# A change to a kernel

A Trainium2 kernel in Tile for eight cores. Each change is traced through the code before it is run; then its result is given, and at the end why.

## The inputs

From the reference program:

~~~python
D_MODEL = 1024
BATCH = 1
SEQ = 512
DEPTH = 2
GRID_W = 64
CTX_LEN = 256
HEAD_DIM = 64
N_Q_HEADS = 8
N_KV_HEADS = 2
Q_PER_KV = N_Q_HEADS // N_KV_HEADS
ATTN_WIDTH = N_Q_HEADS * HEAD_DIM
KV_WIDTH = N_KV_HEADS * HEAD_DIM
WINDOW = 128
BLOCK = 128
ROPE_BASE = 10000.0
POOL_WINDOWS = (2, 4, 8, 16)
POOL_GROUP = 64
POOL_WIDTH = POOL_GROUP * len(POOL_WINDOWS)
CONV_WIDTH = 256
CONV_K = 31
N_BRANCH = 3
SPLIT_POOL = POOL_WIDTH
SPLIT_Q = SPLIT_POOL + ATTN_WIDTH
SPLIT_K = SPLIT_Q + KV_WIDTH
SPLIT_V = SPLIT_K + KV_WIDTH
SPLIT_CONV = SPLIT_V + 2 * CONV_WIDTH
IN_WIDTH = SPLIT_CONV + N_BRANCH * D_MODEL
D_FF = 4 * D_MODEL
ALPHA = (2 * DEPTH) ** 0.25
BETA = (8 * DEPTH) ** -0.25
LN_EPS = 1e-5
NEG = -1e30
kernel_name = "hybrid_pool_swa_conformer_deepnorm_dit"
_drawn_inputs = setup_float32
def setup_float32(seed: int = 0) -> dict:
    key = jax.random.key(0)
    ks = jax.random.split(key, 32)
    f = jnp.float32
    D = D_MODEL
    def nrm(k, shape, s):
        return jax.random.normal(k, shape, f) * s
    return {
        "x": nrm(ks[0], (BATCH, SEQ, D), 1.0),
        "c": nrm(ks[1], (BATCH, D), 1.0),
        "ctx": nrm(ks[2], (BATCH, CTX_LEN, D), 1.0),
        "c_ctx": nrm(ks[3], (D,), 1.0),
        "w_mod": nrm(ks[4], (DEPTH, D, 6 * D), 0.5 * D ** -0.5),
        "b_mod": nrm(ks[5], (DEPTH, 6 * D), 0.02),
        "w_in": nrm(ks[6], (DEPTH, D, IN_WIDTH), D ** -0.5),
        "b_in": nrm(ks[7], (DEPTH, IN_WIDTH), 0.02),
        "pool_w": nrm(ks[8], (DEPTH, len(POOL_WINDOWS), POOL_GROUP, POOL_GROUP), POOL_GROUP ** -0.5),
        "pool_scale": 1.0 + nrm(ks[9], (DEPTH, POOL_WIDTH), 0.02),
        "w_pool_out": nrm(ks[10], (DEPTH, POOL_WIDTH, D), POOL_WIDTH ** -0.5),
        "attn_sink": nrm(ks[11], (DEPTH, N_Q_HEADS), 0.5),
        "w_attn_out": nrm(ks[12], (DEPTH, ATTN_WIDTH, D), ATTN_WIDTH ** -0.5),
        "conv_w": nrm(ks[13], (DEPTH, CONV_K, CONV_WIDTH), CONV_K ** -0.5),
        "conv_b": nrm(ks[14], (DEPTH, CONV_WIDTH), 0.02),
        "conv_ln_g": 1.0 + nrm(ks[15], (DEPTH, CONV_WIDTH), 0.02),
        "conv_ln_b": nrm(ks[16], (DEPTH, CONV_WIDTH), 0.02),
        "w_conv_out": nrm(ks[17], (DEPTH, CONV_WIDTH, D), CONV_WIDTH ** -0.5),
        "w_out": nrm(ks[18], (DEPTH, D, D), BETA * D ** -0.5),
        "ln1_g": 1.0 + nrm(ks[19], (DEPTH, D), 0.02),
        "ln1_b": nrm(ks[20], (DEPTH, D), 0.02),
        "w_mlp1": nrm(ks[21], (DEPTH, D, D_FF), D ** -0.5),
        "b_mlp1": nrm(ks[22], (DEPTH, D_FF), 0.02),
        "w_mlp2": nrm(ks[23], (DEPTH, D_FF, D), BETA * D_FF ** -0.5),
        "b_mlp2": nrm(ks[24], (DEPTH, D), 0.02),
        "ln2_g": 1.0 + nrm(ks[25], (DEPTH, D), 0.02),
        "ln2_b": nrm(ks[26], (DEPTH, D), 0.02),
    }
def setup_float32(seed=0):
    import zlib
    import numpy as np
    out = dict(_drawn_inputs(seed))
    spreads = {}
    factors = {'ctx': 8.0,
     'c_ctx': 4.197,
     'b_mod': 3.352,
     'b_in': 8.0,
     'pool_scale': 8.0,
     'attn_sink': 8.0,
     'w_attn_out': 2.76,
     'conv_b': 8.0,
     'conv_ln_g': 8.0,
     'conv_ln_b': 8.0,
     'b_mlp1': 8.0,
     'b_mlp2': 8.0}
    for name, (base, spread) in spreads.items():
        noise = np.random.default_rng([zlib.crc32(name.encode()), seed]).standard_normal(out[name].shape)
        drawn = base * np.exp(spread * noise) if base else spread * noise
        out[name] = __import__('jax').numpy.asarray(drawn.astype(out[name].dtype))
    for name, factor in factors.items():
        out[name] = (out[name] * factor).astype(out[name].dtype)
    return out
def setup_inputs():
    return {k: jnp.asarray(v).astype(jnp.bfloat16) for k, v in setup_float32(0).items()}
~~~

## The kernel

This version passes the check below. Parts that the changes do not touch are left out, as marked.

~~~python
import ml_dtypes
import numpy as np
from concourse import bass, mybir
BF = mybir.dt.bfloat16
F32 = mybir.dt.float32
AF = mybir.ActivationFunctionType
ALU = mybir.AluOpType
AX = mybir.AxisListType
RG = [list(range(8))]
ALPHA = 4.0 ** 0.25
EPS = 1e-5
NEG = -1e30
NG = 3
T = 256
f = 32
CTX = 2
NWARM = 7
def input_shard_spec():
    m = ("core_a", "core_b", "hbm")
    return {
        "w_mod": (None, m, None),
        "ctx": (None, m, None),
        "c": (None, m),
        "c_ctx": (m,),
        "w_mlp1": (None, None, m),
        "b_mlp1": (None, m),
        "w_mlp2": (None, m, None),
    }
def _tables():
    bf = ml_dtypes.bfloat16
    a = np.arange(128)
    ident = np.eye(128, dtype=np.float32)
    up = np.where(a[:, None] < a[None, :], NEG, 0.0).astype(np.float32)
    lo = np.where(a[:, None] > a[None, :], NEG, 0.0).astype(np.float32)
    swap = np.zeros((128, 128), np.float32)
    swap[a, a ^ 16] = 1.0
    mi = (a[:, None] % 64 == np.arange(64)[None, :]).astype(np.float32)
    gm = (a[:, None] // 32 == np.arange(4)[None, :]).astype(np.float32)
    blk = 0.25 * (a[:, None] % 32 == a[None, :] % 32)
    cb = np.concatenate([ident, up, lo, swap, mi, gm, blk], axis=1).astype(bf)
    t = np.arange(512)
    inv = 10000.0 ** (-np.arange(16, dtype=np.float64) / 16)
    d = np.arange(64)
    pos = np.where(d[:, None] < 32, (t // 64)[None, :], (t % 64)[None, :])
    ang = pos * inv[d % 16][:, None]
    sgn = np.where((d % 32) < 16, 1.0, -1.0)[:, None]
# ... lines 47 to 49 left out
    icnt = np.zeros((8, 768), np.float32)
# ... lines 51 to 60 left out
    return cb, rope, icnt, taps.reshape(8, 32).astype(bf)
def v1(n):
    return .06 + n / 960
def v2(n):
    return .065 + n / 1920
def sc(n):
    return .095 + n / 1200
class Tok:
    __slots__ = ("t",)
    def __init__(self, t=0.0):
        self.t = t
class Ev:
    def __init__(self):
        self.tok = None
    def set(self, tok):
        self.tok = tok
TICK = 3.4133
T0 = 19.9
KINDS = ("qkv", "conv", "dwconv", "attn", "gates", "convnorm", "pool", "phase2", "mlp", "phase4")
PRIO = {}
for _k, _a, _b in (
        ("qkv", (-13.8, -11.1, -20.5), (114.8, 122.6, 124.4)),
        ("conv", (-1.8, 9.2, 38.7), (156.2, 93.2, 215.3)),
        ("dwconv", (0.3, 75.0, 54.7), (36.7, 152.3, 193.9)),
        ("attn", (-1.5, 67.3, 94.2), (28.1, 28.9, -11.2)),
        ("gates", (18.1, 34.9, 97.2), (95.8, 178.8, -4.2)),
        ("convnorm", (-4.9, 4.6, 59.9), (73.7, 53.7, 117.7)),
        ("pool", (36.4, 36.9, 90.8), (90.3, 11.7, 199.9)),
        ("phase2", (52.4, -5.4, -2.5), (54.2, 128.9, 159.3)),
        ("mlp", (69.4, 13.6, 103.4), (137.6, 7.1, -5.4)),
        ("phase4", (-8.1, 22.5, 3.0), (115.8, 199.2, 20.7)),
# ... lines 92 to 94 left out
BIAS = 0.001
PRIO_X = {"modB": 36.4, "late": 58.5, "w0": 79.9, "w1": 106.9}
ORDER = [0, 1, 2]
LAT = {"PE": 0.2, "V": 0.14, "S": 0.16, "CD": 0.38, "D": 1.9, "P": 0.2}
class Sched:
    def __init__(self, banks):
        self.free_at = {"PE": 0.0, "V": 0.0, "S": 0.0, "D": 0.0, "P": 0.0}
        self.banks = [0.0] * banks
        self.threads = []
        self.n = 0
        self.cols = {}
        self.hot = {}
    def rate(self, i):
        if self.cols.get(i - 1, 0.0) < 3060:
            self.hot[i] = 0
            return 0.5
        self.hot[i] = self.hot.get(i - 1, 0) + 1
        return 1.0 if self.hot[i] == 1 else 0.8125
    def pe(self, t, work):
        while work > 1e-6:
            i = int(t / TICK + 1e-9)
            r = self.rate(i)
            w = min(work, ((i + 1) * TICK - t) * r)
            self.cols[i] = self.cols.get(i, 0.0) + w * 2200
            work -= w
            t = t + w / r + 1e-7
        return t
    def add(self, gen, prio):
        self.n += 1
        th = [prio, self.n, gen, None]
        self.threads.append(th)
        self.step(th, None)
    def step(self, th, val):
        try:
            th[3] = th[2].send(val)
        except StopIteration:
            th[3] = None
            self.threads.remove(th)
    def est(self, th):
# ... lines 134 to 149 left out
        return t
    def free(self, tok):
        self.banks.append(tok.t)
    def run(self):
# ... lines 154 to 187 left out
def kernel(tc, ins, outs):
# ... lines 189 to 191 left out
    cb_d = nc.inline_tensor(cb_np, name="tab_cb")
# ... lines 193 to 198 left out
    E = mybir.EngineType
# ... lines 200 to 203 left out
def _emit(tc, nc, ins, out, wp, ap, tp, pp, pid, gpid, cb_d, rope_d, icnt_d, taps_d):
    V, S, PE, dma, gdma = nc.vector, nc.scalar, nc.tensor, nc.sync.dma_start, nc.gpsimd.dma_start
    sch = Sched(8)
    last_pe = [None]
    def mm(*a, **k):
        last_pe[0] = PE.matmul(*a, **k)
    def psum(dt=F32):
        n = 512 if dt == F32 else 1024
        t_ = pp.tile([128, n], dt, name="ps_f" if dt == F32 else "ps_b", tag="ps")
        return t_
    x = ins["x"][0]
    xt = ap.tile([96, 1024], BF, name="xt", tag="ff0")
    dma(out=xt[0:64, :], in_=x.rearrange("(g s) d -> g s d", g=2)[:, bass.ds(pid * 32, 32), :])
    sdma = S.dma_start
    c2 = wp.tile([2, 128], BF, name="c2")
# ... lines 219 to 221 left out
    cb = wp.tile([128, 708], BF, name="cb")
    sdma(out=cb[:, 0:128], in_=cb_d[:, 0:128])
    cb_rest = lambda: dma(out=cb[:, 128:708], in_=cb_d[:, 128:708])
    ident, mup, mlo, swap, mi = cb[:, 0:128], cb[:, 128:256], cb[:, 256:384], cb[:, 384:512], cb[:, 512:576]
    wmod = {}
    def mod_pieces(l):
        t_ = wp.tile([128, 6144], BF, name=f"wmod{l}", tag="wmod")
        wmod[l] = t_
        src = ins["w_mod"][l]
        return [(lambda h=h: dma(out=t_[:, h * 1024:(h + 1) * 1024], in_=src[:, h * 1024:(h + 1) * 1024]), .79) for h in range(6)]
    def win_pieces(l):
        wi = wp.tile([128, 8, 672], BF, name=f"win{l}", tag="wmod" if l else "win0")
        win[l] = wi
        src = ins["w_in"][l].rearrange("(k p) c -> p k c", p=128)
        ps = [(0, 64, pid * 64 + 256, .73), (64, 64, (pid // 4) * 64 + 768, .73), (128, 64, (pid // 4) * 64 + 896, .73),
              (192, 32, pid * 32 + 1024, .45), (224, 32, pid * 32, .45), (256, 32, pid * 32 + 1280, .45)]
        r = [(lambda o=o, n=n, c=c: dma(out=wi[:, :, o:o + n], in_=src[:, :, bass.ds(c, n)]), d) for o, n, c, d in ps]
        for h in range(4):
            r.append((lambda h=h: dma(out=wi[:, h * 2:h * 2 + 2, 288:672], in_=src[:, h * 2:h * 2 + 2, bass.ds(pid * 384 + 1536, 384)]), 0.58))
        return r
    def wb_pieces(l):
        t_ = wp.tile([128, 8, 1024], BF, name=f"wb{l}", tag="wb")
        wb[l] = t_
        a = ins["w_attn_out"][l].rearrange("(r i p) n -> i r p n", i=4, p=16)
        c = ins["w_conv_out"][l].rearrange("(r i p) n -> i r p n", i=2, p=16)
        po = ins["w_pool_out"][l].rearrange("(k p) n -> p k n", p=128)
        r = [(lambda i=i: dma(out=t_[:, i, :], in_=a[i]), .79) for i in range(4)]
        r += [(lambda i=i: dma(out=t_[:, 4 + i, :], in_=c[i]), .79) for i in range(2)]
        r += [(lambda i=i: dma(out=t_[:, 6 + i, :], in_=po[:, i, :]), .79) for i in range(2)]
        return r
    def big_pieces(store, l, nm, src, K, n, step):
        t_ = wp.tile([128, K, n], BF, name=f"{nm}{l}", tag=nm)
        store[l] = t_
        s_ = src.rearrange("(k p) n -> p k n", p=128)
        return [(lambda h=h: dma(out=t_[:, h:h + step, :], in_=s_[:, h:h + step, :]), step * n * 256 / 334e3) for h in range(0, K, step)]
    win, wb, wo, w1, w2 = {}, {}, {}, {}, {}
    rA = wp.tile([32, 128], BF, name="rA")
    rB = wp.tile([105, 128], BF, name="rB")
    rM = wp.tile([96, 128], BF, name="rM")
# ... lines 261 to 270 left out
    skb = wp.tile([128, 2], BF, name="skb")
    taps = wp.tile([128, 2, 16], BF, name="taps")
    gfin = wp.tile([128, 256], BF, name="gfin")
    bfin = wp.tile([128, 256], BF, name="bfin")
    blk = wp.tile([128, 128], F32, name="blk")
    bd = wp.tile([128, 2, 2, 256], BF, name="bd")
    pw1 = wp.tile([128, 2, 2, 64], BF, name="pw1")
    def small_params(after):
        def gdma(**k):
            i_ = nc.gpsimd.dma_start(**k)
            tc.add_manual_dep(i_.ins, after.ins.name, mybir.DependencyInfo(mybir.DependencyClass.Sync, mybir.DependencyReason.DATA),
                              reason="after the first exchanges")
        nc.gpsimd.memset(taps[:], 0.0)
        gdma(out=skb[:], in_=ins["attn_sink"][:, bass.ds(gpid, 1)].rearrange("l o -> o l").to_broadcast([128, 2]))
        def conv_taps(l):
            for s in range(2):
                gdma(out=taps[s * 64:s * 64 + 32, l, 0:16 - s],
                     in_=ins["conv_w"][l][s:31:2, :].rearrange("t c -> c t")[bass.ds(gpid * 32, 32), :])
# ... lines 289 to 309 left out
    rope = wp.tile([128, 1024], BF, name="rope")
    icnt = wp.tile([128, 768], F32, name="icnt")
# ... lines 312 to 318 left out
        dma(out=rB[i * 16:i * 16 + 16, :], in_=ins[nm].rearrange("l (k p) -> (l k) p", p=128))
    dma(out=rB[80:88, :], in_=ins["b_mlp1"].rearrange("l (k p) -> (l k) p", p=128))
    dma(out=rB[88:92, :], in_=ins["pool_scale"].rearrange("l (k p) -> (l k) p", p=128))
    loaded = {}
    def loader():
# ... lines 324 to 333 left out
        for nm, mk, gate in plan:
            if gate:
                yield evs[gate]
            for fn, d in mk():
                tok = yield ("D", d, [])
                i_ = fn()
                if last_pe[0] is not None:
                    tc.add_manual_dep(i_.ins, last_pe[0].ins.name,
# ... lines 342 to 347 left out
    ones = wp.tile([128, 1], BF, name="ones")
    V.memset(ones[:], 1.0)
    onesD = wp.tile([128, 128], BF, name="onesD")
    V.memset(onesD[:], 1.0 / 1024)
    onesC = wp.tile([128, 128], BF, name="onesC")
    V.memset(onesC[:], 1.0 / 256)
    eps = wp.tile([128, 1], F32, name="eps")
    V.memset(eps[:], EPS)
    def bc(p8, k=8):
        return p8.unsqueeze(2).to_broadcast([128, k, f])
    def bm(pf, k=8):
        return pf.unsqueeze(1).to_broadcast([128, k, f])
    def k8(ps_):
        return ps_[:, 0:8 * f].rearrange("p (c t) -> p c t", t=f)
    cf = wp.tile([2, 128], F32, name="cf")
# ... lines 363 to 366 left out
    sc2 = wp.tile([2, 128], BF, name="sc2")
# ... lines 368 to 370 left out
    scT = wp.tile([128, 2], BF, name="scT")
    S.activation(scT[:], pst[:, 0:2], AF.Copy)
    pm0 = psum()
    def compute_mod(l, pm, c0, c1):
        for c in range(c0, c1):
            mm(pm[:, (c - c0) * 2:(c - c0) * 2 + 2], wmod[l][:, c * 128:(c + 1) * 128], scT[:], start=True, stop=True)
    def share_mod(l, pm, c0, c1):
        n = (c1 - c0) * 2
        mine = wp.tile([128, n], F32, name=f"mmine{l}{c0}")
        V.tensor_copy(mine[:], pm[:, 0:n])
        allm = ap.tile([128, 8, n], F32, name=f"mall{l}{c0}", tag=f"oam{l}{c0}")
        with tc.collective(replica_groups=RG, shared_outs=[allm[:]], sems=1, stream="mod") as cc:
            (rv,) = cc.sems
            inc = cc.remote_dma_broadcast_einops(allm[:], mine[:], remote_sem=rv, repeat="R p e -> S p R e")
            cc.wait_inc(rv, inc, acquire=[allm[:]])
        return allm
    def spread_mod(l, allm, c0, c1):
        v0, v1 = c0 // 8, c1 // 8
        m = mods[l]
        for t in range(2):
            V.tensor_reduce(m[:, t, v0:v1, :].rearrange("p v k -> p (v k)"),
                            allm[:].rearrange("p r (e t) -> p t e r", t=2)[:, t], axis=AX.X, op=ALU.add)
        V.tensor_tensor(m[:, :, v0:v1, :].rearrange("p t v k -> p t (v k)"), m[:, :, v0:v1, :].rearrange("p t v k -> p t (v k)"),
                        prM[:, l, c0:c1].unsqueeze(1).to_broadcast([128, 2, c1 - c0]), op=ALU.add)
    mods = {l: wp.tile([128, 2, 6, 8], F32, name=f"mod{l}") for l in range(2)}
    st = wp.tile([96, 2, 6], F32, name="st")
# ... lines 397 to 399 left out
    mv = wp.tile([96, 2], F32, name="mv")
    V.bn_aggr(mv[:], st[:])
    rs = wp.tile([96, 1], F32, name="rs")
# ... lines 403 to 407 left out
    xn = ap.tile([96, 1024], BF, name="xn", tag="ff1")
# ... lines 409 to 420 left out
    for g in order:
        n_ = tp.tile([128, 8, f], BF, name="n0", tag=f"h{g}")
# ... lines 423 to 427 left out
        Hn[g] = ap.tile([128, 8, 8, f], BF, name=f"Hn{g}", tag=f"P{g}")
# ... lines 429 to 437 left out
    prM = wp.tile([128, 2, 48], F32, name="prM")
# ... lines 439 to 446 left out
    for g in order:
        X[g] = ap.tile([128, 8, f], BF, name=f"X{g}", tag=f"X{g}")
# ... lines 449 to 451 left out
    prA = wp.tile([128, 32], F32, name="prA")
    for t0 in sch.free_at:
        sch.free_at[t0] = T0
# ... lines 455 to 458 left out
    prB = wp.tile([128, 105], F32, name="prB")
    sk = wp.tile([128, 2], F32, name="sk")
    dg = wp.tile([128, 2, 16, 64], BF, name="dg")
# ... lines 462 to 485 left out
    def gbias(l):
        t_ = wp.tile([128, 2, 8], F32, name=f"gb{l}")
        V.tensor_tensor(t_[:], mods[l][:, :, 5, :], prB[:, 64 + 8 * l:72 + 8 * l].unsqueeze(1).to_broadcast([128, 2, 8]), op=ALU.mult)
        gb[l] = t_
    def modB():
        yield loaded["m0"]
        for l, c0, c1, w_, e in ((0, 16, 48, "m0", "mod0"), (1, 0, 48, "wm1", "mod1")):
# ... lines 493 to 508 left out
    def layer_norm(u, k, on, tu, g):
        p = yield ("ps", "PE", [tu])
        pm = psum()
        t = yield ("PE", .027 * k, [tu], 1)
        for i in range(k):
            mm(pm[:, 0:f], on[:], u[:, i, :], start=(i == 0), stop=(i == k - 1))
        t = yield ("V", v1(k * f), [t])
        d = tp.tile([128, 8, f], BF, name="ln_d", tag=f"ln_d{g}")
        V.tensor_tensor(d[:, 0:k, :], u[:, 0:k, :], bm(pm[:, 0:f], k), op=ALU.subtract)
        sch.free(t)
        q = tp.tile([128, 8, f], BF, name="ln_q", tag=f"ln_q{g}")
        t = yield ("S", sc(k * f), [t])
        S.activation(q[:, 0:k, :], d[:, 0:k, :], AF.Square)
        p = yield ("ps", "PE", [t])
        pv = psum()
        t = yield ("PE", .027 * k, [t], 1)
        for i in range(k):
            mm(pv[:, 0:f], on[:], q[:, i, :], start=(i == 0), stop=(i == k - 1))
        t = yield ("S", .17, [t])
        r = tp.tile([128, f], F32, name="ln_r", tag=f"ln_r{g}")
        S.activation(r[:], pv[:, 0:f], AF.Ln, bias=eps[:])
        sch.free(t)
        t = yield ("S", .12, [t])
        rb = tp.tile([128, f], BF, name="ln_rb", tag=f"ln_rb{g}")
        S.activation(rb[:], r[:], AF.Exp, scale=-0.5)
        t = yield ("V", v2(k * f), [t])
        n = tp.tile([128, 8, f], BF, name="ln_n", tag=f"ln_q{g}")
        V.tensor_tensor(n[:, 0:k, :], d[:, 0:k, :], bm(rb[:], k), op=ALU.mult)
        return n, t
    wide = {}
    def spread(l, which, tag, src, after):
        t = yield ("S", .31, after)
        w_ = wp.tile([128, 8, f], BF, name=f"w_{tag}{l}", tag=f"w_{tag}")
        S.activation(w_[:], bc(src), AF.Copy)
        wide[which] = (w_, t)
# ... lines 544 to 570 left out
    def affine(dst, n, a, b_, tn, g):
        t = yield ("V", v2(256), [tn])
        t_ = tp.tile([128, 8, f], BF, name="aff", tag=f"aff{g}")
        V.tensor_tensor(t_[:], n, wide[a][0][:], op=ALU.mult)
        t = yield ("V", v2(256), [t])
        V.tensor_tensor(dst, t_[:], wide[b_][0][:], op=ALU.add)
        return t
    def exchange(buf, src, stream, dur, tsrc, **pat):
        own = pat.pop("own", None)
        own = buf[:] if own is None else own
        t = yield ("CD", dur, [Tok(tsrc.t + .38)])
        with tc.collective(replica_groups=RG, shared_outs=[own], sems=1, stream=stream) as cc:
            (rv,) = cc.sems
            d_ = pat.pop("dst", None)
            inc = cc.remote_dma_broadcast_einops(buf[:] if d_ is None else d_, src, remote_sem=rv, **pat)
            cc.wait_inc(rv, inc, acquire=[own])
        return t
    def gather_h(l, g, h, th):
        dst = ap.tile([128, 8, 8, f], BF, name=f"H{g}", tag=f"H{g}")
        t = yield from exchange(dst, h[:].rearrange("p k f -> p (k f)"), f"g{g}", 1.46, th,
                                dst=dst[:].rearrange("p r k f -> p r (k f)"), repeat="R p e -> S p R e")
        return dst, t
    def start_h(g):
# ... lines 594 to 596 left out
        H[0, g] = ap.tile([128, 8, 8, f], BF, name=f"H{g}", tag=f"H{g}")
# ... lines 598 to 623 left out
    def layer(l):
# ... lines 625 to 628 left out
        pqk, papb, pcb = prA[:, 18 + l:19 + l], prA[:, 20 + l:21 + l], prB[:, 103 + l:104 + l]
        Q, K, VV, F_, G_, FT, GT, FA, FTA = {}, {}, {}, {}, {}, {}, {}, {}, {}
# ... lines 631 to 636 left out
        XL = ap.tile([128, 544], BF, name="XL", tag=f"XL{l}")
        XC = ap.tile([128, 288], BF, name="XC", tag="XC") if not last else None
# ... lines 639 to 642 left out
        for g in full:
            F_[g] = ap.tile([128, T], BF, name=f"F{g}", tag=f"F{g}")
            FA[g] = ap.tile([64, T], BF, name=f"FA{g}", tag=f"FA{g}")
        wdep = [loaded["win1"]] if last else []
        def qkv(g):
# ... lines 648 to 660 left out
            for h in range(2):
                tv_ = yield ("PE", .22, [(HE, HE2)[h][l, g]])
                for k in range(h * 4, h * 4 + 4):
                    o = k % 2 * 64
                    mm(pv[o:o + 64, 0:T], wi[:, k, 128:192], rhs(k), start=(k < 2), stop=(k > 5))
            K[g] = ap.tile([64, T], BF, name=f"K{g}", tag=f"K{g}")
            Q[g] = ap.tile([64, T], BF, name=f"Q{g}", tag=f"Q{g}")
            if g == CTX:
                if not last:
                    t1 = yield ("V", .39, [t])
                    V.tensor_scalar(Q[g][:], p1[0:64, 0:T], pqk[0:64, :], 0.125, op0=ALU.add, op1=ALU.mult)
                t = yield ("S", .36, [t])
                S.activation(K[g][:], p1[64:128, 0:T], AF.Identity, bias=pqk[64:128, :])
                sch.free(t)
            else:
                if not last:
                    yield loaded["rope"]
                t1 = yield ("V", .395, [t])
                r1 = tp.tile([128, T], BF, name="rt1", tag=f"rt1{g}")
                V.scalar_tensor_tensor(r1[:], p1[:, 0:T], pqk, rope[:, g * T:g * T + T], op0=ALU.add, op1=ALU.mult)
                t2 = yield ("V", .395, [t])
                r2 = tp.tile([128, T], BF, name="rt2", tag=f"rt2{g}")
                V.scalar_tensor_tensor(r2[:], p1[:, 0:T], pqk, rope[:, 512 + g * T:512 + g * T + T], op0=ALU.add, op1=ALU.mult)
                sch.free(t2)
                p = yield ("ps", "PE", [t2])
                pq = psum()
                t = yield ("PE", .45, [t2])
                for o in range(2):
                    mm(pq[0:64, o * T:o * T + T], ident[:, o * 64:o * 64 + 64], r1[:], start=True, stop=False)
                    mm(pq[0:64, o * T:o * T + T], swap[:, o * 64:o * 64 + 64], r2[:], start=False, stop=True)
                t1 = yield ("S", .3, [t])
                S.activation(K[g][:], pq[0:64, T:2 * T], AF.Copy)
                t = yield ("V", .33, [t])
                V.tensor_scalar(Q[g][:], pq[0:64, 0:T], 0.125, None, op0=ALU.mult)
                t = Tok(max(t.t, t1.t))
                sch.free(t)
            tqk = t
            t = yield ("S", .36, [tv_])
            vT = tp.tile([128, T], BF, name="vT", tag=f"vT{g}")
            S.activation(vT[:], pv[:, 0:T], AF.Identity, bias=pvb)
            sch.free(t)
            p = yield ("ps", "PE", [t])
# ... lines 703 to 706 left out
            VV[g] = ap.tile([128, 2, 64], BF, name=f"V{g}", tag=f"V{g}")
# ... lines 708 to 711 left out
        def conv(g):
# ... lines 713 to 724 left out
            sg = tp.tile([128, T], F32, name="sg", tag=f"sg{g}")
            V.tensor_scalar(sg[64:96, :], p2[64:96, 0:T], papb[64:96, :], -44.0, op0=ALU.add, op1=ALU.max)
            tp_ = yield ("V", .39, [t])
            V.tensor_scalar(xp[32:64, 15 + o:15 + o + T], p2[32:64, 0:T], papb[32:64, :], None, op0=ALU.add)
            tb = yield ("S", .31, [tb])
            S.activation(sg[64:96, :], sg[64:96, :], AF.Exp, scale=-1.0)
            yield ("S", .36, [t])
            S.activation(xp[96:128, 14 + o:14 + o + T], p2[32:64, 0:T], AF.Identity, bias=papb[32:64, :])
            tb = yield ("S", .31, [tb])
            S.activation(sg[64:96, :], sg[64:96, :], AF.Ln, bias=1.0)
            tb = yield ("S", .31, [tb])
            S.activation(sg[0:32, :], sg[64:96, :], AF.Exp, scale=-1.0)
            t = yield ("V", .4, [tb])
            V.scalar_tensor_tensor(xp[0:32, 15 + o:15 + o + T], p2[0:32, 0:T], papb[0:32, :], sg[0:32, :], op0=ALU.add, op1=ALU.mult)
            sch.free(t)
            t = yield ("V", .15, [t])
            V.tensor_copy(xp[64:96, 14 + o:14 + o + T], xp[0:32, 15 + o:15 + o + T])
            ev["xp", g].set(t)
        def dwconv(g):
            parts = [(CTX, 0, 0, 512), (CTX, 128, 128, 640)] if g == CTX else [(0, 0, 0, 0), (1, T, 0, T)]
            W = 128 if g == CTX else T
            ts = []
            for g2 in ([CTX] if g == CTX else [0, 1]):
                ts.append((yield ev["xp", g2]))
            ts.append((yield evs["dg"]))
            tl_ = yield evs["late"]
            yield loaded["rope"]
            p = yield ("ps", "PE", ts)
            xp = XC if g == CTX else XL
            pc = psum()
            for h in range(4):
                t = yield ("PE", .43 * W / T, ts)
                for j in range(h * 4, h * 4 + 4):
                    for i, (g2, o, fo, io) in enumerate(parts):
                        mm(pc[i * 64:i * 64 + 64, 0:W], dg[:, l, j, :], xp[:, o + 2 * j:o + 2 * j + W], start=(j == 0), stop=(j == 15))
            tfr, fin = [], {}
            tpe = t
            for i, (g2, o, fo, io) in enumerate(parts):
                tw = yield ("V", v1(W), [tpe])
                pw = tp.tile([128, T], F32, name="pw", tag=f"sg{g2}")
                V.tensor_tensor(pw[96:128, 0:W], pc[i * 64 + 32:i * 64 + 64, 0:W], icnt[96:128, io:io + W], op=ALU.mult)
                tc_ = yield ("S", sc(W) + .05, [tpe, tl_])
                S.activation(F_[g2][64:96, fo:fo + W], pc[i * 64:i * 64 + 32, 0:W], AF.Identity, bias=pcb[64:96, :])
                tfr.append(Tok(max(tc_.t, tw.t)))
                t = yield ("V", v1(W), [tw])
                V.tensor_tensor(F_[g2][96:128, fo:fo + W], pw[96:128, 0:W], xp[96:128, 14 + o:14 + o + W], op=ALU.subtract)
                fin[g2] = Tok(max(t.t, tc_.t, fin[g2].t if g2 in fin else 0))
            for g2 in fin:
                ev["fc", g2].set(fin[g2])
            sch.free(Tok(max(x_.t for x_ in tfr)))
        def attn(g):
            ts = []
            for g2 in ([CTX] if g == CTX else [CTX, 0, 1]):
                ts.append((yield ev["qkv", g2]))
            ts.append((yield evs["sk"]))
            mx = tp.tile([128, 2, 3], F32, name="mx", tag=f"mx{g}")
            V.tensor_copy(mx[:], sk[:, l:l + 1].unsqueeze(2).to_broadcast([128, 2, 3]))
            ac = tp.tile([128, 2, 3], F32, name="ac", tag=f"ac{g}")
# ... lines 783 to 809 left out
            nm = tp.tile([128, 2], F32, name="nm", tag=f"nm{g}")
            Pr = tp.tile([128, 2, 640], BF, name="Pr", tag=f"Pr{g}")
            PT = tp.tile([128, 2, 640], BF, name="PT", tag=f"PT{g}")
            dn = tp.tile([128, 2], F32, name="dn", tag=f"dn{g}")
            dgn = tp.tile([128, 2, 128], BF, name="dgn", tag=f"dgn{g}")
# ... lines 815 to 864 left out
            for i in range(max(nbs)):
                for b_ in range(2):
                    if i >= nbs[b_]:
                        continue
                    kb = locs[b_][i - 2] if i >= 2 else i
                    vg = kb // 2 if i >= 2 else CTX
                    mm(po[b_ * 64:b_ * 64 + 64, 0:128], VV[vg][:, kb % 2, :], PT[:, b_, i * 128:i * 128 + 128],
                       start=(i == 0), stop=(i == nbs[b_] - 1))
            t1 = yield ("V", v1(128), [t])
            V.tensor_copy(FA[g][:, 0:128], po[0:64, 0:128])
            t = yield ("S", sc(128), [t])
            S.activation(FA[g][:, 128:256], po[64:128, 0:128], AF.Copy)
            t = Tok(max(t.t, t1.t))
            sch.free(t)
            ev["fa", g].set(t)
        def gates(g):
            tH = yield HE[l, g]
            for w_ in wdep:
                yield w_
            wi = win[l]
            if not last:
                yield loaded["wg0"]
            G_[g] = ap.tile([128, 3, T], BF, name=f"G{g}", tag=f"G{g}")
            for c in range(3):
                p = yield ("ps", "PE", [tH])
                pg = psum()
                for h in range(2):
                    t = yield ("PE", .43, [(HE, HE2)[h][l, g]])
                    for k in range(h * 4, h * 4 + 4):
                        mm(pg[:, 0:T], wi[:, k, 288 + c * 128:288 + c * 128 + 128], H[l, g][:, :, k, :], start=(k == 0), stop=(k == 7))
                t = yield ("V", .39, [t])
                e = tp.tile([128, T], F32, name="ge", tag=f"ge{c % 2}{g}")
                V.tensor_scalar(e[:], pg[:, 0:T], (prB[:, 100 + c:101 + c] if l else prA[:, 12 + c:13 + c]), -44.0, op0=ALU.add, op1=ALU.max)
                sch.free(t)
                t = yield ("S", .31, [t])
                S.activation(e[:], e[:], AF.Exp, scale=-1.0)
                t = yield ("S", .31, [t])
                S.activation(e[:], e[:], AF.Ln, bias=1.0)
                t = yield ("S", .31, [t])
                S.activation(G_[g][:, c, :], e[:], AF.Exp, scale=-1.0)
            GT[g] = ap.tile([128, 8, 3, f], BF, name=f"GT{g}", tag=f"GT{g}")
            t = yield from exchange(GT[g], G_[g][:], f"x{g}", .55, t, rearrange="R p c (S f) -> S p R c f")
            ev["gt", g].set(t)
        def feats(g):
            tb = yield ev["fc", g]
            FT[g] = ap.tile([128, 4, f], BF, name=f"FT{g}", tag=f"FT{g}")
            t = yield from exchange(FT[g], F_[g][64:128, :].rearrange("p (s f) -> p s f", f=f), f"c{g}", .1, tb,
                                    rearrange="R (i p) S f -> S (R p) i f", sizes={"p": 16})
            ev["ft", g].set(t)
        def featsa(g):
            ta = yield ev["fa", g]
            FTA[g] = ap.tile([128, 4, f], BF, name=f"FTA{g}", tag=f"FTA{g}")
            t = yield from exchange(FTA[g], FA[g][:].rearrange("p (s f) -> p s f", f=f), f"g{g}", .1, ta,
                                    rearrange="R (i p) S f -> S (R p) i f", sizes={"p": 16})
            ev["fta", g].set(t)
        cvs, pls = {}, {}
        def convnorm(g):
            tf = yield ev["ft", g]
            n, t = yield from layer_norm(FT[g][:, 0:2, :], 2, onesC, tf, g)
            z = tp.tile([128, 2, f], F32, name="z", tag=f"z{g}")
# ... lines 925 to 928 left out
            zc = tp.tile([128, 2, f], F32, name="zc", tag=f"zc{g}")
# ... lines 930 to 937 left out
            cv = tp.tile([128, 2, f], BF, name="cv", tag=f"cv{g}")
# ... lines 939 to 941 left out
        def pool(g):
# ... lines 943 to 950 left out
            pl = tp.tile([128, 2, f], BF, name="pl", tag=f"pl{g}")
# ... lines 952 to 957 left out
        def phase2(g):
# ... lines 959 to 966 left out
            xa = tp.tile([128, 8, f], BF, name="xa", tag=f"xa{g}")
# ... lines 968 to 970 left out
            for br, wk in ((0, (6, 7)), (2, (4, 5)), (1, (0, 1, 2, 3))):
# ... lines 972 to 988 left out
                y = tp.tile([128, 8, f], BF, name=f"y{br}", tag=f"y{br}{g}")
# ... lines 990 to 992 left out
                if len(ys) == 2:
                    t01 = yield ("V", .2, [t])
                    m01 = tp.tile([128, 8, f], BF, name="m01", tag=f"m01{g}")
                    V.tensor_tensor(m01[:], ys[0][:], ys[1][:], op=ALU.add)
            t = yield ("V", .2, [t])
            mm_ = tp.tile([128, 8, f], BF, name="mm", tag=f"mm{g}")
# ... lines 999 to 1008 left out
            u = tp.tile([128, 8, f], BF, name="u", tag=f"u{g}")
            ut = tp.tile([128, 8, f], BF, name="ut", tag=f"ge0{g}")
# ... lines 1011 to 1015 left out
            X[g] = ap.tile([128, 8, f], BF, name=f"X{g}", tag=f"X{g}")
            t = yield from affine(X[g][:], n1[:], (l, "l1g"), (l, "l1b"), t, g)
            n2, t = yield from layer_norm(X[g], 8, onesD, t, g)
            h = tp.tile([128, 8, f], BF, name="h", tag=f"h{g}")
# ... lines 1020 to 1025 left out
        R8, PTL = {}, {}
        def mlp(g):
# ... lines 1028 to 1030 left out
            ff = ap.tile([128, 4, T], BF, name=f"ff{g}", tag=f"ff{g}")
            tfs = []
            pend = None
            def evac(c, p_, t):
                t = yield ("S", .36, [t])
                rl = tp.tile([128, T], BF, name="rl", tag=f"rl{c % 2}{g}")
                S.activation(rl[:], p_[:, 0:T], AF.Relu, bias=prB[:, 80 + 4 * l + c:81 + 4 * l + c])
                sch.free(t)
                t = yield ("V", .2, [t])
                V.tensor_tensor(ff[:, c, :], rl[:], rl[:], op=ALU.mult)
                tfs.append(t)
# ... lines 1042 to 1054 left out
            Pt = PTL[g] = ap.tile([128, 2, 8, 4, f], BF, name=f"P{g}", tag=f"P{g}")
            tl = []
            def evac2(j, p_, t):
                dst = Pt[:, j // 2].rearrange("p s m t -> p m s t")[:, j % 2 * 2:j % 2 * 2 + 2]
                srcp = p_[:].rearrange("p (m s t) -> p m s t", m=2, t=f)
# ... lines 1060 to 1089 left out
        def sums(g):
            for h in range(2):
                tl = yield ev["pt", g, h]
                if h == 0:
                    R8[g] = ap.tile([128, 2, 8, 4, f], BF, name=f"R8{g}", tag=f"H{g}")
                t = yield from exchange(R8[g], PTL[g][:, h].rearrange("p s m t -> p s (m t)"), f"{'gx'[h]}{g}", .73, tl, own=R8[g][:, h],
                                        dst=R8[g][:, h].rearrange("p r m t -> p r (m t)"), rearrange="R p S e -> S p R e")
                ev["r8", g, h].set(t)
        def phase4(g):
# ... lines 1099 to 1102 left out
            xa = tp.tile([128, 8, f], BF, name="xa4", tag=f"xa4{g}")
            V.scalar_tensor_tensor(xa[:], X[g][:], ALPHA, bc(gb[l][:, lc, :]), op0=ALU.mult, op1=ALU.add)
            yield evs[f"wideB{l}"]
            u = tp.tile([128, 8, f], BF, name="u", tag=f"u{g}")
            tu = []
            for h in range(2):
                tr = yield ev["r8", g, h]
                if h == 0:
                    p = yield ("ps", "PE", [tr])
                    p_ = psum()
                t = yield ("PE", .45, [tr])
                for r in range(8):
                    mm(p_[:, h * 128:h * 128 + 128], ident, R8[g][:, h, r, :, :], start=(r == 0), stop=(r == 7))
                t = yield ("V", v1(128), [t])
                V.tensor_tensor(u[:, h::2, :], p_[:, h * 128:h * 128 + 128].rearrange("p (q t) -> p q t", t=f), xa[:, h::2, :], op=ALU.add)
                tu.append(t)
            sch.free(t)
            n1, t = yield from layer_norm(u, 8, onesD, t, g)
            X[g] = ap.tile([128, 8, f], BF, name=f"X{g}", tag=f"X{g}")
            t = yield from affine(X[g][:], n1[:], (l, "l2g"), (l, "l2b"), t, g)
            tm = yield evs["wideC"]
            n2, t = yield from layer_norm(X[g], 8, onesD, t, g)
            h = tp.tile([128, 8, f], BF, name="h", tag=f"h{g}")
# ... lines 1126 to 1131 left out
        def finish(g):
            yield ev["h2", g]
            xa = tp.tile([128, 2, 4, f], BF, name="xa4", tag=f"xa4{g}")
            for h in range(2):
                txa = yield ("V", .2, [])
                V.scalar_tensor_tensor(xa[:, h], X[g][:, h::2, :], ALPHA, gb[l][:, 0, h::2].unsqueeze(2).to_broadcast([128, 4, f]),
                                       op0=ALU.mult, op1=ALU.add)
            st = tp.tile([128, 2, 6], F32, name="st4", tag=f"st4{g}")
            for h in range(2):
                tr = yield ev["r8", g, h]
                if h == 0:
                    p = yield ("ps", "PE", [tr])
                    p_ = psum()
                pu = p_[:, h * 128:h * 128 + 128]
                t = yield ("PE", .51, [tr, txa])
                mm(pu, xa[:, h].rearrange("p q t -> p (q t)"), ident, start=True, stop=False)
                for r in range(8):
                    mm(pu, R8[g][:, h, r].rearrange("p q t -> p (q t)"), ident, start=False, stop=(r == 7))
                t = yield ("V", v1(128), [t])
                V.bn_stats(st[:, h, :], pu)
            mv = tp.tile([128, 4], F32, name="mv4", tag=f"mv4{g}")
# ... lines 1153 to 1160 left out
            t = yield ("V", .07, [t])
            V.tensor_copy(mv[:, 2:4], pm[:, 0:2])
            sch.free(t)
            ts = yield ("V", .07, [t])
            V.scalar_tensor_tensor(mv[:, 0:1], mv[:, 2:3], mv[:, 2:3], mv[:, 3:4], op0=ALU.mult, op1=ALU.subtract)
            t = yield ("V", .4, [t])
            d = tp.tile([128, 256], F32, name="d4", tag=f"ge0{g}")
            V.scalar_tensor_tensor(d[:], p_[:, 0:256], mv[:, 2:3], gfin[:], op0=ALU.subtract, op1=ALU.mult)
            sch.free(t)
            ts = yield ("S", .17, [ts])
            rs4 = tp.tile([128, 1], F32, name="rs4", tag=f"rs4{g}")
            S.activation(rs4[:], mv[:, 0:1], AF.Ln, bias=eps[:], scale=-1.0)
            ts = yield ("S", .12, [ts])
            S.activation(rs4[:], rs4[:], AF.Exp, scale=-0.5)
            t = yield ("V", .4, [t, ts])
            o_ = tp.tile([128, 256], BF, name="o_", tag=f"m01{g}")
            V.scalar_tensor_tensor(o_[:], d[:], rs4[:], bfin[:], op0=ALU.mult, op1=ALU.add)
            oa = ap.tile([128, 8, 256], BF, name=f"oa{g}", tag=f"P{g}")
# ... lines 1179 to 1183 left out
        def go(fn, i, g):
            k = "phase4" if fn is finish else fn.__name__
            sch.add(fn(g), PRIO[l, k, g])
# ... lines 1187 to 1198 left out
    def second():
        yield evs["mod1"]
        layer(1)
# ... lines 1202 to 1204 left out
~~~

## The check

Each version is built for the chip and then run in the instruction-level simulator with its race detector on. The run must end, and the outputs must be finite and agree with the reference within bounds. A version can fail by a data race, a semaphore race, a deadlock, NaN or inf, wrong values, a read of memory that it has not written, or a refusal by the build. The simulator fills memory that was never written with NaN and refuses most reads of bytes that still belong to an earlier tile. Tile gives a tile its slot at its first write; tiles of one tag take their slots in the order in which the code first writes them, while other ready work may be reordered; a deadlock over slots is found when the kernel is built. The race detector takes semaphore waits and drains, with what follows from them, as order. Queue order serves between TensorE's matmuls and transposes, except in the row-tile case below; on another engine it does not order a compute instruction's write after an earlier compute instruction's read, whatever the distance. It also counts as data races, when nothing orders them, two engines on one PSUM bank and 32-partition quadrant, reads included; two matmuls from different row tiles of one tiling mode into one bank and quadrant; and two Pool instructions in which different Q7 cores both read or both write the same 16 partitions, the cores being counted from each operand's start partition. A wait on an engine's compute instruction covers its earlier compute instructions. Most reads of SBUF or PSUM bytes last written under another tensor's name are refused, padding included.

## Change 1, to the kernel above

~~~diff
--- before.py
+++ after.py
@@ -37,7 +37,7 @@
     mi = (a[:, None] % 64 == np.arange(64)[None, :]).astype(np.float32)
     gm = (a[:, None] // 32 == np.arange(4)[None, :]).astype(np.float32)
     blk = 0.25 * (a[:, None] % 32 == a[None, :] % 32)
-    cb = np.concatenate([ident, up, lo, swap, mi, gm, blk], axis=1).astype(bf)
+    cb = np.concatenate([ident, up, lo, swap, mi, gm, blk, ident[:, 0:64] / 8, swap[:, 0:64] / 8], axis=1).astype(bf)
     t = np.arange(512)
     inv = 10000.0 ** (-np.arange(16, dtype=np.float64) / 16)
     d = np.arange(64)
@@ -79,21 +79,21 @@
 KINDS = ("qkv", "conv", "dwconv", "attn", "gates", "convnorm", "pool", "phase2", "mlp", "phase4")
 PRIO = {}
 for _k, _a, _b in (
-        ("qkv", (-13.8, -11.1, -20.5), (114.8, 122.6, 124.4)),
-        ("conv", (-1.8, 9.2, 38.7), (156.2, 93.2, 215.3)),
-        ("dwconv", (0.3, 75.0, 54.7), (36.7, 152.3, 193.9)),
-        ("attn", (-1.5, 67.3, 94.2), (28.1, 28.9, -11.2)),
-        ("gates", (18.1, 34.9, 97.2), (95.8, 178.8, -4.2)),
-        ("convnorm", (-4.9, 4.6, 59.9), (73.7, 53.7, 117.7)),
-        ("pool", (36.4, 36.9, 90.8), (90.3, 11.7, 199.9)),
-        ("phase2", (52.4, -5.4, -2.5), (54.2, 128.9, 159.3)),
-        ("mlp", (69.4, 13.6, 103.4), (137.6, 7.1, -5.4)),
-        ("phase4", (-8.1, 22.5, 3.0), (115.8, 199.2, 20.7)),
+        ("qkv", (-8.1, -24.0, -5.8), (146.8, 141.2, 127.5)),
+        ("conv", (-22.1, 10.7, 35.7), (134.4, 91.9, 172.2)),
+        ("dwconv", (5.0, 60.8, 103.9), (105.0, 99.9, -12.2)),
+        ("attn", (-6.9, 15.3, 86.3), (79.1, 119.7, 104.4)),
+        ("gates", (5.4, 85.0, 86.8), (158.1, 184.6, 124.4)),
+        ("convnorm", (-8.6, 13.8, 20.1), (95.4, 89.9, 68.3)),
+        ("pool", (56.5, 79.6, 45.4), (33.4, 223.8, 186.0)),
+        ("phase2", (10.0, -1.4, 12.6), (129.4, 135.9, 159.5)),
+        ("mlp", (59.1, 17.4, 78.1), (139.1, 28.8, 82.9)),
+        ("phase4", (66.6, 50.4, 44.8), (36.2, 128.0, 42.9)),
 ):
     for _g in range(3):
         PRIO[0, _k, _g], PRIO[1, _k, _g] = _a[_g], _b[_g]
-BIAS = 0.001
-PRIO_X = {"modB": 36.4, "late": 58.5, "w0": 79.9, "w1": 106.9}
+BIAS = 0.002
+PRIO_X = {"modB": 21.9, "late": 29.1, "w0": 38.6, "w1": 30.6}
 ORDER = [0, 1, 2]
 LAT = {"PE": 0.2, "V": 0.14, "S": 0.16, "CD": 0.38, "D": 1.9, "P": 0.2}
 class Sched:
@@ -219,10 +219,11 @@
     sdma(out=c2[0:1, :], in_=ins["c"][:, :])
     sdma(out=c2[1:2, :], in_=ins["c_ctx"][:].unsqueeze(0))
     sdma(out=xt[64:96, :], in_=ins["ctx"][0])
-    cb = wp.tile([128, 708], BF, name="cb")
+    cb = wp.tile([128, 836], BF, name="cb")
     sdma(out=cb[:, 0:128], in_=cb_d[:, 0:128])
-    cb_rest = lambda: dma(out=cb[:, 128:708], in_=cb_d[:, 128:708])
+    cb_rest = lambda: dma(out=cb[:, 128:836], in_=cb_d[:, 128:836])
     ident, mup, mlo, swap, mi = cb[:, 0:128], cb[:, 128:256], cb[:, 256:384], cb[:, 384:512], cb[:, 512:576]
+    id8, sw8 = cb[:, 708:772], cb[:, 772:836]
     wmod = {}
     def mod_pieces(l):
         t_ = wp.tile([128, 6144], BF, name=f"wmod{l}", tag="wmod")
@@ -663,14 +664,14 @@
                 for k in range(h * 4, h * 4 + 4):
                     o = k % 2 * 64
                     mm(pv[o:o + 64, 0:T], wi[:, k, 128:192], rhs(k), start=(k < 2), stop=(k > 5))
-            K[g] = ap.tile([64, T], BF, name=f"K{g}", tag=f"K{g}")
-            Q[g] = ap.tile([64, T], BF, name=f"Q{g}", tag=f"Q{g}")
+            QK = ap.tile([64, 2 * T], BF, name=f"QK{g}", tag=f"QK{g}")
+            Q[g], K[g] = QK[:, 0:T], QK[:, T:2 * T]
             if g == CTX:
                 if not last:
                     t1 = yield ("V", .39, [t])
                     V.tensor_scalar(Q[g][:], p1[0:64, 0:T], pqk[0:64, :], 0.125, op0=ALU.add, op1=ALU.mult)
-                t = yield ("S", .36, [t])
-                S.activation(K[g][:], p1[64:128, 0:T], AF.Identity, bias=pqk[64:128, :])
+                t = yield ("V", .39, [t])
+                V.tensor_scalar(K[g][:], p1[64:128, 0:T], pqk[64:128, :], None, op0=ALU.add)
                 sch.free(t)
             else:
                 if not last:
@@ -686,13 +687,10 @@
                 pq = psum()
                 t = yield ("PE", .45, [t2])
                 for o in range(2):
-                    mm(pq[0:64, o * T:o * T + T], ident[:, o * 64:o * 64 + 64], r1[:], start=True, stop=False)
-                    mm(pq[0:64, o * T:o * T + T], swap[:, o * 64:o * 64 + 64], r2[:], start=False, stop=True)
-                t1 = yield ("S", .3, [t])
-                S.activation(K[g][:], pq[0:64, T:2 * T], AF.Copy)
-                t = yield ("V", .33, [t])
-                V.tensor_scalar(Q[g][:], pq[0:64, 0:T], 0.125, None, op0=ALU.mult)
-                t = Tok(max(t.t, t1.t))
+                    mm(pq[0:64, o * T:o * T + T], (id8, ident[:, 64:128])[o], r1[:], start=True, stop=False)
+                    mm(pq[0:64, o * T:o * T + T], (sw8, swap[:, 64:128])[o], r2[:], start=False, stop=True)
+                t = yield ("S", .55, [t])
+                S.activation(QK[:], pq[0:64, :], AF.Copy)
                 sch.free(t)
             tqk = t
             t = yield ("S", .36, [tv_])
@@ -728,8 +726,6 @@
             V.tensor_scalar(xp[32:64, 15 + o:15 + o + T], p2[32:64, 0:T], papb[32:64, :], None, op0=ALU.add)
             tb = yield ("S", .31, [tb])
             S.activation(sg[64:96, :], sg[64:96, :], AF.Exp, scale=-1.0)
-            yield ("S", .36, [t])
-            S.activation(xp[96:128, 14 + o:14 + o + T], p2[32:64, 0:T], AF.Identity, bias=papb[32:64, :])
             tb = yield ("S", .31, [tb])
             S.activation(sg[64:96, :], sg[64:96, :], AF.Ln, bias=1.0)
             tb = yield ("S", .31, [tb])
@@ -738,7 +734,7 @@
             V.scalar_tensor_tensor(xp[0:32, 15 + o:15 + o + T], p2[0:32, 0:T], papb[0:32, :], sg[0:32, :], op0=ALU.add, op1=ALU.mult)
             sch.free(t)
             t = yield ("V", .15, [t])
-            V.tensor_copy(xp[64:96, 14 + o:14 + o + T], xp[0:32, 15 + o:15 + o + T])
+            V.tensor_copy(xp[64:128, 14 + o:14 + o + T], xp[0:64, 15 + o:15 + o + T])
             ev["xp", g].set(t)
         def dwconv(g):
             parts = [(CTX, 0, 0, 512), (CTX, 128, 128, 640)] if g == CTX else [(0, 0, 0, 0), (1, T, 0, T)]
@@ -749,29 +745,41 @@
             ts.append((yield evs["dg"]))
             tl_ = yield evs["late"]
             yield loaded["rope"]
-            p = yield ("ps", "PE", ts)
             xp = XC if g == CTX else XL
-            pc = psum()
+            pcs = []
+            for i in range(2):
+                p = yield ("ps", "PE", ts)
+                pcs.append(psum())
             for h in range(4):
                 t = yield ("PE", .43 * W / T, ts)
                 for j in range(h * 4, h * 4 + 4):
                     for i, (g2, o, fo, io) in enumerate(parts):
-                        mm(pc[i * 64:i * 64 + 64, 0:W], dg[:, l, j, :], xp[:, o + 2 * j:o + 2 * j + W], start=(j == 0), stop=(j == 15))
-            tfr, fin = [], {}
-            tpe = t
-            for i, (g2, o, fo, io) in enumerate(parts):
-                tw = yield ("V", v1(W), [tpe])
-                pw = tp.tile([128, T], F32, name="pw", tag=f"sg{g2}")
-                V.tensor_tensor(pw[96:128, 0:W], pc[i * 64 + 32:i * 64 + 64, 0:W], icnt[96:128, io:io + W], op=ALU.mult)
-                tc_ = yield ("S", sc(W) + .05, [tpe, tl_])
-                S.activation(F_[g2][64:96, fo:fo + W], pc[i * 64:i * 64 + 32, 0:W], AF.Identity, bias=pcb[64:96, :])
-                tfr.append(Tok(max(tc_.t, tw.t)))
+                        mm(pcs[i][i * 64:i * 64 + 64, 0:W], dg[:, l, j, :], xp[:, o + 2 * j:o + 2 * j + W], start=(j == 0), stop=(j == 15))
+            fin, tws, tcs = {}, [], []
+            pws = [tp.tile([128, T], F32, name="pw", tag=f"sg{g2}") for g2 in ((2, 2) if g == CTX else (0, 1))]
+            def evac(i, eng, tin):
+                g2, o, fo, io = parts[i]
+                pc = pcs[i]
+                if eng == "V":
+                    x_ = yield ("V", v1(W), [tin])
+                    V.tensor_tensor(pws[i][96:128, io % 256:io % 256 + W], pc[i * 64 + 32:i * 64 + 64, 0:W], icnt[96:128, io:io + W], op=ALU.mult)
+                else:
+                    x_ = yield ("S", sc(W) + .05, [tin, tl_])
+                    S.activation(F_[g2][64:96, fo:fo + W], pc[i * 64:i * 64 + 32, 0:W], AF.Identity, bias=pcb[64:96, :])
+                return x_
+            tv0 = yield from evac(0, "V", t)
+            ts1 = yield from evac(1, "S", t)
+            tv1 = yield from evac(1, "V", ts1)
+            sch.free(tv1)
+            ts0 = yield from evac(0, "S", tv0)
+            sch.free(ts0)
+            for i, tw, tc_ in ((0, tv0, ts0), (1, tv1, ts1)):
+                g2, o, fo, io = parts[i]
                 t = yield ("V", v1(W), [tw])
-                V.tensor_tensor(F_[g2][96:128, fo:fo + W], pw[96:128, 0:W], xp[96:128, 14 + o:14 + o + W], op=ALU.subtract)
+                V.tensor_tensor(F_[g2][96:128, fo:fo + W], pws[i][96:128, io % 256:io % 256 + W], xp[96:128, 14 + o:14 + o + W], op=ALU.subtract)
                 fin[g2] = Tok(max(t.t, tc_.t, fin[g2].t if g2 in fin else 0))
             for g2 in fin:
                 ev["fc", g2].set(fin[g2])
-            sch.free(Tok(max(x_.t for x_ in tfr)))
         def attn(g):
             ts = []
             for g2 in ([CTX] if g == CTX else [CTX, 0, 1]):
@@ -870,11 +878,9 @@
                     vg = kb // 2 if i >= 2 else CTX
                     mm(po[b_ * 64:b_ * 64 + 64, 0:128], VV[vg][:, kb % 2, :], PT[:, b_, i * 128:i * 128 + 128],
                        start=(i == 0), stop=(i == nbs[b_] - 1))
-            t1 = yield ("V", v1(128), [t])
-            V.tensor_copy(FA[g][:, 0:128], po[0:64, 0:128])
-            t = yield ("S", sc(128), [t])
-            S.activation(FA[g][:, 128:256], po[64:128, 0:128], AF.Copy)
-            t = Tok(max(t.t, t1.t))
+            for b_ in range(2):
+                t = yield ("V", v1(128), [t])
+                V.tensor_copy(FA[g][:, b_ * 128:b_ * 128 + 128], po[b_ * 64:b_ * 64 + 64, 0:128])
             sch.free(t)
             ev["fa", g].set(t)
         def gates(g):
@@ -1107,16 +1113,15 @@
             tu = []
             for h in range(2):
                 tr = yield ev["r8", g, h]
-                if h == 0:
-                    p = yield ("ps", "PE", [tr])
-                    p_ = psum()
+                p = yield ("ps", "PE", [tr])
+                p_ = psum()
                 t = yield ("PE", .45, [tr])
                 for r in range(8):
-                    mm(p_[:, h * 128:h * 128 + 128], ident, R8[g][:, h, r, :, :], start=(r == 0), stop=(r == 7))
+                    mm(p_[:, 0:128], ident, R8[g][:, h, r, :, :], start=(r == 0), stop=(r == 7))
                 t = yield ("V", v1(128), [t])
-                V.tensor_tensor(u[:, h::2, :], p_[:, h * 128:h * 128 + 128].rearrange("p (q t) -> p q t", t=f), xa[:, h::2, :], op=ALU.add)
+                V.tensor_tensor(u[:, h::2, :], p_[:, 0:128].rearrange("p (q t) -> p q t", t=f), xa[:, h::2, :], op=ALU.add)
                 tu.append(t)
-            sch.free(t)
+                sch.free(t)
             n1, t = yield from layer_norm(u, 8, onesD, t, g)
             X[g] = ap.tile([128, 8, f], BF, name=f"X{g}", tag=f"X{g}")
             t = yield from affine(X[g][:], n1[:], (l, "l2g"), (l, "l2b"), t, g)
@@ -1136,13 +1141,13 @@
                 txa = yield ("V", .2, [])
                 V.scalar_tensor_tensor(xa[:, h], X[g][:, h::2, :], ALPHA, gb[l][:, 0, h::2].unsqueeze(2).to_broadcast([128, 4, f]),
                                        op0=ALU.mult, op1=ALU.add)
+            pus = []
             st = tp.tile([128, 2, 6], F32, name="st4", tag=f"st4{g}")
             for h in range(2):
                 tr = yield ev["r8", g, h]
-                if h == 0:
-                    p = yield ("ps", "PE", [tr])
-                    p_ = psum()
-                pu = p_[:, h * 128:h * 128 + 128]
+                p = yield ("ps", "PE", [tr])
+                pus.append(psum())
+                pu = pus[h][:, 0:128]
                 t = yield ("PE", .51, [tr, txa])
                 mm(pu, xa[:, h].rearrange("p q t -> p (q t)"), ident, start=True, stop=False)
                 for r in range(8):
@@ -1163,10 +1168,12 @@
             sch.free(t)
             ts = yield ("V", .07, [t])
             V.scalar_tensor_tensor(mv[:, 0:1], mv[:, 2:3], mv[:, 2:3], mv[:, 3:4], op0=ALU.mult, op1=ALU.subtract)
-            t = yield ("V", .4, [t])
             d = tp.tile([128, 256], F32, name="d4", tag=f"ge0{g}")
-            V.scalar_tensor_tensor(d[:], p_[:, 0:256], mv[:, 2:3], gfin[:], op0=ALU.subtract, op1=ALU.mult)
-            sch.free(t)
+            for h in range(2):
+                t = yield ("V", .25, [t])
+                V.scalar_tensor_tensor(d[:, h * 128:h * 128 + 128], pus[h][:, 0:128], mv[:, 2:3], gfin[:, h * 128:h * 128 + 128],
+                                       op0=ALU.subtract, op1=ALU.mult)
+                sch.free(t)
             ts = yield ("S", .17, [ts])
             rs4 = tp.tile([128, 1], F32, name="rs4", tag=f"rs4{g}")
             S.activation(rs4[:], mv[:, 0:1], AF.Ln, bias=eps[:], scale=-1.0)
~~~

### Trace

1. The hunks in order.
 - `_tables`: two 64-column blocks appended to `cb`.
 - `PRIO`, `BIAS`, `PRIO_X`: new numbers, so a new emission order.
 - `cb` tile: 708 to 836 columns; new views `id8`, `sw8`.
 - `qkv`: `K` and `Q` become halves of one tile, tag `QK{g}`; context K moves from S to V; the 0.125 factor moves into the stationary operand; one S copy evacuates `pq`.
 - `conv`: S write of `xp[96:128]` removed; the V copy widened to 64 partitions.
 - `dwconv`: two banks `pcs`, two `pws` tiles (tag `sg…`), new helper `evac`, new free points.
 - `attn`: both halves of `po` copied by V.
 - `phase4`: one bank per half. `finish`: two banks `pus`; `d` computed in two halves.

2. Table. Columns: 128·4 = 512, `mi` to 576, `gm` to 580, `blk` to 708, then 772 and 836. `id8` is 708:772 and `sw8` 772:836, which matches. `dma(out=cb[:, 128:836], …)` writes them under the name `cb`, and the views carry that dependency. Growth is 256 bytes per partition. 1/8 is exact in bf16.

3. Rotary matmul. For o=0, `id8` gives r1[m]/8 for m in 0..63 and `sw8` adds r2[m^16]/8; for o=1 the unscaled columns 64:128 give K. Does the second `start=True` damage the first group in the same bank? The o=0 group has stopped before o=1 starts; by the Trainium skill's PSUM page the flag clears bits and not data, and nothing accumulates into columns 0:256 afterwards. The S copy reads `pq[0:64, :]`, 512 fp32, one bank, into `QK` [64, 512]. Q gets the factor once, since the V multiply by 0.125 is gone.

4. Context branch. `V.tensor_scalar(K[g][:], p1[64:128, 0:T], pqk[64:128, :], None, op0=ALU.add)` has one PSUM tensor, an SBUF pointer scalar on the same partitions, and a 64-partition output at 0. That is legal for V. `sch.free(t)` now follows the K read; the Q read was emitted before it, so both readers precede the free. In the last layer only columns 256:512 of context `QK` are written; is the Q half read? Its producer was also skipped there before, and `ev["qkv", CTX]` feeds other groups' attention through K and V. The score lines in `attn` are left out, so no reader can be shown; the printed code gives none. A slice of a slice is already used as `ident[:, o * 64:…]`, so `Q[g][:]` resolves.

5. `conv`. The removed S activation put p2[32:64]+bias at `xp[96:128, 14+o:14+o+T]`. V writes the same value to `xp[32:64, 15+o:…]`. The new copy takes xp[0:64] at 15+o to xp[64:128] at 14+o, so rows 32:64 arrive at 96:128. Source and destination partitions are disjoint, so the two-port overlap hazard does not occur. Both source halves are written by earlier V instructions, and Tile adds the read-after-write waits. The event `ev["xp", g]` is set after the copy, so `dwconv` is emitted later. With S gone, p2's remaining printed readers precede `sch.free(t)`.

6. `dwconv` matmuls. Latent: i=0 writes `pcs[0][0:64, 0:256]`, i=1 `pcs[1][64:128, 0:256]`. j=0 starts each bank, j=7 accumulates, j=15 stops. Each bank now has one group. Contraction is over 128 rows, so no row tiles arise. Column tiles 0 and 64 fit the output partitions.

7. Evacuation. Order: V on bank 0 rows 32:64; S on bank 1 rows 64:96; V on bank 1 rows 96:128; free; S on bank 0 rows 0:32; free. Could V and S meet in one bank? The pairs lie in different quadrants, and Tile serialises accesses by two engines to one bank anyway. Two banks are taken and two are freed, each after both of its reads are emitted. Helper closures: `parts`, `pcs`, `pws`, `W`, `tl_` are all bound before use.

8. `pws` indexing. Latent: io 0 and 256 give `io % 256` = 0, columns 0:256, matching the later read. Context: io 512 gives 0:128, io 640 gives 128:256, again the same on write and read. Rows 96:128 are written before the subtraction reads them.

9. Do the two context `pws`, both tag `sg2`, deadlock? The pool depth is left out with `kernel`; take one slot as the worst case. Write of pws[0] takes the slot. Write of pws[1] is emitted next and needs pws[0] released. That release needs the subtraction for i=0, which is emitted after pws[1]'s write on the same engine. The subtraction needs pws[0], `xp[96:128]` and F_[CTX]; none of these depends on pws[1]. Since slots are given while scheduling and other ready work may be reordered, the subtraction can go ahead; pws[1]'s write follows it. Bank 1's release is merely later.
 Does anything hold the subtraction back? A later tile taking the released bank 1 would wait for pws[1], but the subtraction does not use PSUM and F_[CTX] is a tile with its own tag. No cycle appears, and each tile has its own name and accessors, so no stale read results. The residual risk is a scheduler that stops behind a blocked instruction.

10. Slot sharing with `conv`: `sg` of group g has the same tag, but its last read precedes the event that `dwconv` waits for. The first-write order is therefore sg, then pw.

11. `attn`. `po[64:128, 0:128]` goes to `FA[g][:, 128:256]` on partitions 0:64, a V copy out of PSUM into bf16 SBUF, legal. All 256 columns remain written, and the free follows the second copy.

12. `phase4`. Each h takes a bank, runs eight accumulating matmuls into 0:128, is read by one V add, then freed. Both halves of `u` are written before `layer_norm`. Takes and frees balance.

13. `finish`. `pus[0]` stays held while h=1 is awaited, then `pus[1]`, then the small bank: three per group, six for two latent groups. Eight banks cover that. `sch.free` after the `mv[:, 2:4]` copy returns the small bank; the loop returns one per h. `d` columns h·128 match `gfin` slices, one PSUM tensor input each. Lines 1153 to 1160 are left out; whether they name `p_` cannot be seen.

14. Emission order. Can new priorities break a wait? Printed consumers yield on events set after producers, and `psum()` follows a granted bank, so order is constrained by data. `dwconv` takes one bank and then asks for another; a standstill needs all eight held by threads wanting more. The lines of `run` are left out, and nothing printed forms such a state.

15. Weighing. No certain fault was found. The riskiest new access is the write of context `pws[1]` in a slot that pws[0] may still hold; `V.tensor_tensor(F_[g2][96:128, …], pws[i]…)` for i=0 releases it without needing pws[1]. If something fails, a slot deadlock there comes first, then values. The forecast is a pass.

Verdict before the run: it passes the check (chance of passing: 76 in 100).

### Result

The version deadlocked.

~~~text
concourse.bass_interp.DeadlockException: Deadlock detected!
Tile pw_1205 (needed by I-1391, InstTensorTensor from kernel.py::765) is waiting for a slot of tag 'sg2' of pool 'tp' (bufs=1); all of that tag's slots are held by pw_1204.
If the tiles on a line above must be live at the same time, raise bufs= for their tag or give some of them another tag.
Core 0, ins I-1401, InstTensorTensor from kernel.py::537 deadlocked waiting for instruction I-1391, InstTensorTensor from kernel.py::765 to start in instruction I-1401
Core 0, ins I-1415, InstTensorTensor from kernel.py::575 deadlocked waiting for instruction I-1401, InstTensorTensor from kernel.py::537 to complete in instruction I-1415
Core 0, ins I-1432, InstTensorTensor from kernel.py::577 deadlocked waiting for instruction I-1415, InstTensorTensor from kernel.py::575 to complete in instruction I-1432
Core 0, ins I-1451, InstTensorTensor from kernel.py::779 deadlocked waiting for instruction I-1432, InstTensorTensor from kernel.py::577 to start in instruction I-1451
Core 0, ins I-1458, InstTensorScalarPtr from kernel.py::975 deadlocked waiting for instruction I-1451, InstTensorTensor from kernel.py::779 to start in instruction I-1458
Core 0, ins I-1467, InstTensorTensor from kernel.py::779 deadlocked waiting for instruction I-1391, InstTensorTensor from kernel.py::765 to complete in instruction I-1467
Core 0, ins I-1467, InstTensorTensor from kernel.py::779 deadlocked waiting for instruction I-1458, InstTensorScalarPtr from kernel.py::975 to start in instruction I-1467
Core 0, ins I-1471, InstRemoteDMABroadcastHostgenTriggerAnt from kernel.py::586 deadlocked waiting for instruction I-1432, InstTensorTensor from kernel.py::577 to complete in instruction I-1471
Core 0, ins I-1472, InstRemoteWaitInc from kernel.py::587 deadlocked waiting for instruction I-1471, InstRemoteDMABroadcastHostgenTriggerAnt from kernel.py::586 to complete in instruction I-1472
Core 0, ins I-1475, 
~~~

## Trying a fix

Step 9 named this pair of tiles but dismissed the deadlock. `pw_1204` and `pw_1205` are the two context `pws`; tag `sg2` of pool `tp` has bufs=1. I-1391, line 765, is `evac`'s V write into `pws[1]`. It needs the slot of `pws[0]`, whose last reader is the i=0 subtraction, line 779, I-1451. The code writes that later on V; the lines show it behind I-1391 through I-1401, I-1415 and I-1432. The line-779 wait of I-1467 for I-1391's completion marks it as the i=1 subtraction. The message is cut at I-1475. The new `pws` list set this off by writing both tiles before either subtraction. A repair must let both products be live together. The `io % 256` columns 0:128 and 128:256 are disjoint, so one context tile suffices without another slot or a changed order. Latent parts use `sg0` and `sg1`; no other printed place repeats the slip.

~~~diff
--- before.py
+++ after.py
@@ -757,5 +757,5 @@
                         mm(pcs[i][i * 64:i * 64 + 64, 0:W], dg[:, l, j, :], xp[:, o + 2 * j:o + 2 * j + W], start=(j == 0), stop=(j == 15))
             fin, tws, tcs = {}, [], []
-            pws = [tp.tile([128, T], F32, name="pw", tag=f"sg{g2}") for g2 in ((2, 2) if g == CTX else (0, 1))]
+            pws = [tp.tile([128, T], F32, name="pw", tag=f"sg{g2}") for g2 in ((2,) if g == CTX else (0, 1))] * (2 if g == CTX else 1)
             def evac(i, eng, tin):
                 g2, o, fo, io = parts[i]
~~~

The list still has two entries, but for context both name one tile, so `sg2` is asked for once and I-1391's counterpart has its slot already. Writes and subtractions use matching disjoint columns of rows 96:128, and the space total stays the same. The remaining risk is a second deadlock hidden by the cut message, likely from the new emission order or from a `QK` slot reused across layers. That is judged smaller than the evidence for a pass. Chance of passing: 84 in 100.

The patched version passed the check.

The pass confirms that context `dwconv` needs only one tile: no deadlock remained and the values agreed, with no race reported. It does not show how the patched version behaves on a chip, where it was not run. The patch cures the fault for the check. It keeps the change's two banks, its two latent tiles and its order of evacuation, and gives up only the second context tile. It was not the only possible repair, as "A repair must let both products be live together" has it: emitting the i=0 subtraction before the write of the second context tile would also release the slot in time, at the price of a changed order. No other printed place needs the same mending.

## Why change 1 failed

The deciding rule comes from the message: with its "to start" links, the subtraction was not let past the blocked V write, so a slot that only a later V instruction can release never comes free.

In the passing kernel each trip of the loop wrote and subtracted its own `pw` before the next was written, so one slot served.

On a chip. The build stops while the instructions are being ordered, so no program exists and nothing reaches a chip.

The trace in hindsight. Step 9 found the exact place, took one slot as the worst case, and still closed it: "the subtraction can go ahead; pws[1]'s write follows it." It assumed that permission to reorder other ready work obliges the scheduler to carry a later V instruction past a blocked one. Its "No cycle appears" counted only data dependencies and left out the order on one engine.

"Bank 1's release is merely later" falls with it, since that bank is released only after the write that never starts. Step 15 rested the forecast on the same line.

The printed code gave the warning. `yield from evac(1, "V", ts1)` precedes the loop holding the first tile's last read. Tags carry the group number, so one slot per tag was the natural case. `io % 256` places the two context parts side by side, which has a use only in a shared tile; the patched version passed with such a tile.

To carry over. When a loop of write-then-read is split so that all writes come before the reads, count the tiles of each tag live between them; if there are more of them than the tag has slots, check that the last use of the tile whose slot is wanted can run before the write that wants it, neither standing behind that write on its engine nor waiting for work that does. Do not count on reordering to free the slot.
